# A change to a kernel

A Trainium2 kernel in raw Bass. Each change is traced through the code before it is run; then its result is given, and at the end why.

## The inputs

From the reference program:

~~~python
D_MODEL = 1024
BATCH = 1
SEQ = 1024
DEPTH = 1
DEC_BATCH = 8
DEC_SEQ = 1
PAST_LEN = 2048
PAGE_SIZE = 128
NSA_HEADS = 8
NSA_KV_HEADS = 2
NSA_HPG = NSA_HEADS // NSA_KV_HEADS
HEAD_DIM = 64
CMP_LEN = 32
CMP_STRIDE = 16
CMP_RATIO = CMP_LEN // CMP_STRIDE
CMP_HIDDEN = 256
SEL_BLOCK = 64
SEL_TOPK = 16
WINDOW = 512
Q_BLOCK = 128
SEL_BIG = 1e9
HG_HEADS = 4
HG_DK = 128
HG_DV = 128
HG_CHUNK = 64
REL_BUCKETS = 32
REL_MAX_DIST = 4096
D_FF = ((8 * D_MODEL // 3 + 127) // 128) * 128
CONV_W = 3
DN_ALPHA = (2.0 * DEPTH) ** 0.25
DN_BETA = (8.0 * DEPTH) ** -0.25
LN_EPS = 1e-5
NSA_QW = NSA_HEADS * HEAD_DIM
NSA_KVW = NSA_KV_HEADS * HEAD_DIM
HG_KW = HG_HEADS * HG_DK
HG_VW = HG_HEADS * HG_DV
IN_SIZES = (NSA_QW,) + (NSA_KVW,) * 6 + (3 * NSA_HEADS, HG_KW, HG_KW, HG_VW, HG_VW, 2 * D_MODEL)
D_IN = sum(IN_SIZES)
kernel_name = "nsa_hgrn2_parallel_deepnorm_adaln_step"
~~~

The reference program's inputs, by name, type and shape:

~~~text
x_prompt: float32 [1, 1024, 1024]
x_sample: float32 [8, 1, 1024]
cache_cmp_k: float32 [1, 160, 128, 2, 64]
cache_cmp_v: float32 [1, 160, 128, 2, 64]
cache_sel_k: float32 [1, 160, 128, 2, 64]
cache_sel_v: float32 [1, 160, 128, 2, 64]
cache_win_k: float32 [1, 8, 512, 2, 64]
cache_win_v: float32 [1, 8, 512, 2, 64]
state_hgrn: float32 [1, 8, 4, 128, 128]
state_ffn_conv: float32 [1, 8, 2, 2816]
page_table: int32 [8, 16]
c_prompt: float32 [1, 1024]
c_sample: float32 [8, 1024]
rel_table: float32 [32, 8]
hg_lower_bounds: float32 [2, 512]
w_ada: float32 [1, 1024, 6144]
b_ada: float32 [1, 6144]
w_in: float32 [1, 1024, 5400]
cmp_w1: float32 [1, 2, 2048, 256]
cmp_b1: float32 [1, 2, 256]
cmp_w2: float32 [1, 2, 256, 64]
cmp_b2: float32 [1, 2, 64]
cmp_pe: float32 [1, 2, 32, 64]
w_nsa_o: float32 [1, 512, 1024]
hg_norm_w: float32 [1, 128]
w_hg_o: float32 [1, 512, 1024]
w_out: float32 [1, 1024, 1024]
ln1_g: float32 [1, 1024]
ln1_b: float32 [1, 1024]
w_up: float32 [1, 1024, 2816]
w_gate: float32 [1, 1024, 2816]
conv_w: float32 [1, 3, 2816]
conv_b: float32 [1, 2816]
w_down: float32 [1, 2816, 1024]
ln2_g: float32 [1, 1024]
ln2_b: float32 [1, 1024]
~~~

## The kernel

This version passes the check below. Parts that the changes do not touch are left out, as marked.

~~~python
from contextlib import ExitStack
from collections import namedtuple
import math
import numpy as np
import concourse.bass as bass
from concourse import mybir
ALU = mybir.AluOpType
ACT = mybir.ActivationFunctionType
AX = mybir.AxisListType
F32 = mybir.dt.float32
F32R = mybir.dt.float32r
I32 = mybir.dt.int32
U32 = mybir.dt.uint32
P = 128
D = 1024
KD = D // P
L = 1024
# ... lines 18 to 21 left out
HEADS, KV, HD = 8, 2, 64
HPG = HEADS // KV
GD = KV * HD
STRIDE, CLEN = 16, 32
HID = 256
SELB = 64
TOPK = 16
# ... lines 29 to 34 stand in the diff
FF = 2816
FT = FF // P
EPS = 1e-5
ALPHA = 2.0 ** 0.25
BIG = 1e30
FLT_MIN = 2.0 ** -126
QSCALE = -(HD ** -0.5)
# ... lines 42 to 45 left out
SIZES = (HEADS * HD,) + (GD,) * 6 + (3 * HEADS, HH * DK, HH * DK, HH * DV, HH * DV, 2 * D)
# ... lines 47 to 51 left out
    half = BUCKETS // 2
# ... lines 53 to 88 left out
def build(nc, a, o):
# ... lines 90 to 92 left out
    def sem(name):
        if name in stores:
            return stores[name]
        held.append(nc.alloc_semaphore(name))
        return held[-1]
# ... lines 98 to 103 left out
    def sb(where, name, shape, dt=F32, side=None):
        return where.enter_context(nc.sbuf_tensor(name, shape, dt, side=side))
    with ExitStack() as ctx:
        PS = ctx.enter_context(nc.psum_tensor("PS", [P, 8, 512], F32))
# ... lines 108 to 119 left out
        low0 = (nc.sbuf_base + 31) // 32 * 32
        with ExitStack() as left:
            with ExitStack() as att:
                with ExitStack() as dec:
                    with ExitStack() as h:
# ... lines 125 to 127 left out
                        w0, wide = nc.sbuf_base + 4 * KD * 512, 2 * GD + 3 * HEADS
                        m["w_att"] = SplitWeights(nc, None, sem, "w_att", wide, (
# ... lines 130 to 140 left out
                        m["kcT"] = sb(dec, "kcT", [P, NB, NCD], side="right")
# ... lines 142 to 144 left out
                        m["rows"] = sb(dec, "cache_rows", [P, NB], I32, side="right")
                        cp = m["cp"] = {}
                        for name, shape, offset, dt in (
                                ("w1_or_ada0", [P, 2 * 8, HID], w0 - 4 * KD * 512, F32),
                                ("raw0", [P, STRIDE * GD], w0, F32), ("raw1", [P, STRIDE * GD], w0 + 24 * 4 * wide, F32),
                                ("raw2", [P, STRIDE * GD], w0 + 24 * 4 * wide + 4 * STRIDE * GD, F32),
# ... lines 151 to 166 stand in the diff
                        R, NF = NB * HEADS, PAST // SELB - 2
                        da = m["da"] = {}
                        def place(at_, *tiles):
                            for name, shape in tiles:
                                da[name] = nc.alloc_sbuf_tensor_at(name, shape, F32, offset=at_)
                                at_ += (4 * math.prod(shape[1:]) + 31) // 32 * 32
                        third = 4 * 8 * (2 * CH + 1)
                        for i, part in enumerate((0, 1, 3, 4)):
                            place(low0 + part * third, (f"VS{NB // 2 + i}", [P, STRIDE * GD]))
                        for i, part in enumerate((2, 5)):
                            place(low0 + part * third, (f"kw_raw{i}", [P, NB // 2, 4 * GD]))
                        place(low0 + 4 * 2 * 3 * 8 * (2 * CH + 1), ("vw_raw", [P, NB, 4 * GD]))
# ... lines 179 to 204 left out
            with hg:
                map0 = nc.sbuf_base
                def at(name, shape, offset, dt=F32):
# ... lines 208 to 220 left out
                project_hgrn(nc, a, o, m, PS, sem, at, nc.alloc_sbuf_tensor_at("scan_keep", [P, P], F32, offset=low_at))
# ... lines 222 to 228 left out
                hgrn_and_merge(nc, a, o, m, PS, sem, at)
# ... lines 230 to 234 left out
        def low(name, shape, offset, dt=F32):
# ... lines 236 to 238 left out
        for name, shape, offset in (("cw", [P, 4 * FT], low_at), ("decb", [P, FT, NB], low_at + 352), ("upl", [P, 2, FT], low_at + 1056)):
# ... lines 240 to 245 left out
class Count:
    def __init__(self, eng, sem, n=0):
        self.eng, self.sem, self.n = eng, sem, n
    def __call__(self, ins):
        self.n += 1
        ins.then_inc(self.sem, 1)
# ... lines 252 to 254 left out
    def then(self, ins):
        self(ins)
        self.wait()
LATE = (4, 5, 6, 7, 8, 9, 10, 11)
def modulation_and_norm(nc, a, o, m, PS, sem):
# ... lines 260 to 262 left out
    WR = 3
    w_in = [sem(f"m_w_in{i}") for i in range(WR)]
# ... lines 265 to 278 left out
    with ExitStack() as st:
        def sb(name, shape, dt=F32):
# ... lines 281 to 291 left out
        rows = [P] * NT + [NB]
# ... lines 293 to 334 left out
        def _(pe):
# ... lines 336 to 351 left out
            def rows_back(n):
                pe.wait_ge(row_read, n + 1)
                for j in range(4):
                    at = 9 * (4 * (n % 2) + j)
# ... lines 356 to 509 left out
EVENT_BANK = (6, 7, 1, 2, 3, 4, 5, 0)
FIRST = 4
# ... lines 512 to 514 left out
    def __init__(self, nc, st, sem, name, width, placed=None):
# ... lines 516 to 548 left out
def products(pe, PS, events, weights, mm_done, even_read, odd_read, h_in=()):
    unit = -1
    for e, (u, left, right, rows, cols) in enumerate(events):
# ... lines 552 to 564 left out
def project_attention(nc, a, o, m, PS, sem):
# ... lines 566 to 568 left out
    even_read, odd_read, kT_done, kT_read, stored = (sem("pa_" + x) for x in ("even_read", "odd_read", "kT_done", "kT_read", "stored"))
    cp = m["cp"]
    ptI, ptF, part, cpart, peR, b1R, peT, b1T, w2, b2k, b2v = (cp[x] for x in (
        "ptI", "ptF", "pagepart", "chunkpart", "pe_rows", "b1_rows", "peT", "b1T", "w2", "b2k", "b2v"))
    pt_in, small_in, idx_ready, sum_ready = (cp[x] for x in ("pages_in", "small_in", "idx_ready", "sum_ready"))
    with ExitStack() as st:
        UW = 2 * GD + 3 * HEADS
        units = [(Z_KC, 2 * GD), (Z_KS, 2 * GD), (Z_KW, UW), (Z_Q, 2 * GD), (Z_Q + P, 2 * GD)]
# ... lines 577 to 588 left out
        KVQ = 3 * (NT + 1)
# ... lines 590 to 594 left out
        def _(sp):
            sp.dma_start(m["h_hi_dram"][:, :, :], m["hTh"][:, :, :]).then_inc(spilled, 16)
            sp.dma_start(m["h_lo_dram"][:, :, :], m["hTl"][:, :, :]).then_inc(spilled, 16)
            for u, (z0, cols) in enumerate(units):
                if u < 2:
                    continue
                for s in range(2):
                    weights.room(sp, 2 * u + s)
                    if z0 < Z_KC:
                        wq = weights.raw[:, s, :, 0:cols].rearrange("p k (j g c) -> p k j g c", j=2, g=KV)
                        for g in range(KV):
                            for k in range(4):
                                src = w_dram[:, 4 * s + k, z0 + 256 * g:z0 + 256 * g + P].rearrange("p (j c) -> p j c", j=2)
# ... lines 608 to 620 left out
            for i in range(2):
                sp.dma_start(w2[:, i, :, :], a["cmp_w2"][0, i].rearrange("(h p) d -> p h d", p=P)).then_inc(small_in, 16)
            sp.wait_ge(even_read, (KVQ + 1) // 2)
            sp.wait_ge(odd_read, KVQ // 2)
# ... lines 625 to 643 left out
        def _(pe):
            unit = 0
            for e in range(FIRST, NEV):
                u, left, right, rows, cols = events[e]
# ... lines 648 to 650 left out
                if e >= 8:
                    pe.wait_ge(odd_read if e % 2 else even_read, e // 2 - 3)
# ... lines 653 to 659 left out
                product(pe, PS[0:rows, EVENT_BANK[e % 8], 0:cols], left, right, KD).then_inc(mm_done, 1)
            pe.wait_ge(even_read, (NEV + 1) // 2)
            pe.wait_ge(odd_read, len(events) // 2)
# ... lines 663 to 672 left out
        def read(eng, e, done):
            eng.wait_ge(mm_done, e + 1)
            r, cols = events[e][3:]
            src = PS[0:r, EVENT_BANK[e % 8], 0:cols]
            if eng is nc.scalar:
                ins = eng.activation(dst[e], src, ACT.Copy, scale=1.0 if e < KVQ else QSCALE)
            elif e < KVQ:
                ins = eng.tensor_copy(dst[e], src)
            else:
                ins = eng.tensor_scalar(dst[e], src, QSCALE, None, ALU.mult)
            ins.then_inc(done, 1)
        @block.scalar
        def _(act):
# ... lines 686 to 692 left out
            act.wait_ge(odd_read, KVQ // 2)
            act.wait_ge(even_read, (NEV + 1) // 2)
# ... lines 695 to 698 left out
        def _(pool):
# ... lines 700 to 703 left out
            pool.wait_ge(cp["w1_in0"], 16)
            w1 = cp["w1_or_ada0"]
            pool.tensor_tensor(cp["w1_sum"][:, :, :], w1[:, 0:8, :], w1[:, 8:16, :], ALU.add).then_inc(sum_ready, 1)
            pool.wait_ge(idx_ready, 2)
            pool.wait_ge(weights.lo_done, 2 * len(units))
            pages = a["cache_cmp_k"][0].rearrange("n (c s) g d -> (n c) (s g d)", s=STRIDE)
            for b in range(3):
                if b == 1:
                    pool.wait_ge(mm_done, ends[3])
                pool.indirect_dma_start(cp[f"raw{b}"][:, :], None, pages, bass.IndirectOffsetOnAxis(m["rows"][:, b:b + 1], 0))\
                    .then_inc(cp[f"raw_in{b}"], 16)
        @block.vector
        def _(v):
            for e in range(1, NEV, 2):
                if e == IDX:
# ... lines 719 to 721 left out
                    v.tensor_scalar(m["rows"][:, :], spare(e, P, 0, NB), 8.0, cpart[:, 0:1], ALU.mult, ALU.add).then_inc(idx_ready, 1)
# ... lines 723 to 730 left out
def compress_and_decode(nc, a, o, m, PS, sem):
    ident, kcT, vc, kcTp, vcp, Qz, Qd, qT, rowsI, kv, ksT, kwT, bg, cp, da = (m[x] for x in (
# ... lines 733 to 737 left out
    wa_in, wa_done, wa_read, wa_back, wa_added = (sem("cp_wa_" + x) for x in ("in", "done", "read", "back", "added"))
    caches = [a[x][0].rearrange("n (c s) g d -> (n c) (s g d)", s=STRIDE) for x in ("cache_cmp_k", "cache_cmp_v", "cache_sel_k", "cache_sel_v")]
    loads, units, items = [], [], []
    group = 0
    for which in range(2):
        for pr in (None,) + tuple(range(NB // 2)):
            mine = []
            for b in ((None,) if pr is None else (2 * pr, 2 * pr + 1)):
                mine.append(len(items))
                items.append((len(units), len(mine) - 1, None if b is None else len(loads), group))
                group += 2 if b is None else 4
                if b is not None:
                    loads.append((which, b))
            units.append((which, pr, tuple(mine)))
    NU, SEL0, SELG, NI = len(units), len(loads), group, len(items)
    loads += [(2, b + 4 * x) for b in range(NB // 2) for x in range(2)] + [(3, b) for b in range(4)]
    sel = [(None, None, SEL0 + k, SELG + 4 * k) for k in range(NB)]
    FIRST = (0, NU // 2)
    RING = 4
# ... lines 757 to 772 stand in the diff
        UP = slice(64, 64 + NTAB)
        tab, tab64, oh = da["tab"], da["tab64"][UP, :], da["oh"][UP, :]
        (blkmap, same, seqof, seqofT, headof, earlier, S, Z, SW, imp_ok, x3, mn, sm, coef, gd, PcT, imp, I, rank, smask, xn) = (da[x] for x in (
            "blkmap", "samegroup", "seqof", "seqof_t", "headof", "earlier", "S_sel", "first_scores", "S_win", "is_normal", "x3", "mins_dec",
            "sums_dec", "coef_dec", "gates_dec", "PcT", "imp", "imp_group", "rank_gt", "smask", "xn_dec"))
        SC = Z[:, 0:NCD]
        late_at = [u for u in range(NU) if units[u][1] is not None]
        def late_half(u):
            return int(u - 1 in FIRST)
        def late_weights(n):
            return wbuf[1 - n // (len(LATE) // 2)][:, :, :].rearrange("p (k x) n -> p k (x n)", x=2)
# ... lines 784 to 797 stand in the diff
            for n, ch in enumerate(LATE):
                if n == len(LATE) // 2:
                    sp.wait_ge(wa_done, n)
                    sp.dma_start(wbuf[1][:, :, :], a["cmp_w1"][0, 1].rearrange("(t p) n -> p t n", p=P)).then_inc(w_in[1], 16)
                    sp.wait_ge(l1_done, 2 * (NU // 2))
                elif n:
                    sp.wait_ge(wa_done, n)
                sp.dma_start(late_weights(n), wa_dram[:, :, 512 * ch:512 * ch + 512]).then_inc(wa_in, 16)
                sp.wait_ge(wa_in, 16 * (n + 1))
            sp.wait_ge(wa_done, len(LATE))
            sp.dma_start(tab[64:64 + BUCKETS, :], a["rel_table"][:, :]).then_inc(da["tab_in"], 16)
            sp.dma_start(oh[:, 0:PAST], a["c_oh_dec"][:, 0:PAST]).then_inc(da["far_oh_in"], 16)
            sp.dma_start(oh[:, PAST:], a["c_oh_dec"][:, PAST:]).then_inc(da["near_oh_in"], 16)
            sp.dma_start(da["seqof_t"][:, :], a["c_seqof_t"][:, :]).then_inc(da["small_in"], 16)
            sp.dma_start(da["seqof"][:, :], a["c_seqof"][:, :]).then_inc(da["small_in"], 16)
            sp.dma_start(da["headof"][:, :], a["c_headof"][:, :]).then_inc(da["small_in"], 16)
            sp.dma_start(da["blkmap"][:, :], a["c_blkmap"][:, :]).then_inc(da["rank_in"], 16)
# ... lines 815 to 820 stand in the diff
            decode.sync(sp)
        @block.gpsimd
        def _(pool):
            def load(n):
                which, b = loads[n]
                pool.indirect_dma_start(raw[n % RING][:, :], None, caches[which],
# ... lines 827 to 838 stand in the diff
                u, _, n, base = it
                if n is not None and n + RING < len(loads):
                    pool.wait_ge(tr_done, base + 4)
# ... lines 842 to 851 stand in the diff
                e = G - 3
                pe.wait_ge(odd_read if e % 2 else even_read, e // 2 + 1)
        def transposes(pe, it):
            u, _, n, base = it
            if n is None:
                z = GD * units[u][0]
# ... lines 858 to 864 left out
            for q in range(4):
                G = base + q
# ... lines 867 to 872 left out
        def _(pe):
# ... lines 874 to 882 left out
            def late_back(n):
# ... lines 884 to 886 left out
                last.then_inc(wa_back, 1)
            def layer1(u):
                which, pr, mine = units[u]
                nb, c, nc_ = shape(u)
                w = c // 2
                first = int(u in FIRST)
                wt = wbuf[which]
                pe.wait_ge(d1_done, mine[-1] + 1)
                pe.wait_ge(d2_done, mine[-1] + 1)
                pe.wait_ge(w_in[which], 16)
                pe.wait_ge(pe_ready, which + 1)
                for hh in range(2):
                    col = slice(P * hh, P * hh + P)
                    if u in late_at and hh == late_half(u):
# ... lines 901 to 916 stand in the diff
                nb, c, nc_ = shape(u)
                pe.wait_ge(gelu_done, 2 * u + 2)
                if u:
                    pe.wait_ge(l2_read, u)
                h = H[:, u % 2, :, 0:2 * nb * nc_].rearrange("p h (b g n) -> p h b g n", b=nb, g=KV)
                for g in range(KV):
                    if which == 0:
                        for hh in range(2):
                            last = pe.matmul(PS[HD * g:HD * g + HD, 6, 0:nb * nc_], w2[:, 0, hh, :], h[:, hh, :, g, :],
# ... lines 926 to 931 left out
                last.then_inc(l2_done, 1)
            def first_scores():
# ... lines 934 to 937 left out
                pe.wait_ge(m2_read, 2 * NU)
# ... lines 939 to 962 left out
            pe.wait_ge(summed, 2 * NU)
            pe.wait_ge(wa_added, len(LATE))
            pe.wait_ge(da["far_oh_in"], 16)
            for n in range(4):
                if n == 2:
                    pe.wait_ge(l2_read, NU)
                pe.matmul(PS[0:R, 4 + n, :], tab64, oh[:, 512 * n:512 * n + 512], start=True, stop=False)
            for p_ in range(NB // 2):
# ... lines 971 to 973 left out
                if p_ == 0:
                    pe.wait_ge(pc_ready, 1)
                    pe.transpose(PS[0:NCD, 3, 256:256 + R], SC, ident[0:R, 0:R]).then_inc(pcT_done, 1)
# ... lines 977 to 979 left out
                pe.wait_ge(even_read, read_to(sel[2 * p_ + 1]))
                pe.wait_ge(odd_read, read_to(sel[2 * p_ + 1]))
# ... lines 982 to 987 left out
                if p_ == 0:
                    pe.wait_ge(rank_in, 48)
                    pe.wait_ge(pcT_read, 1)
                    pe.matmul(PS[0:R, 3, 320:352], PcT[0:NCD, :], blkmap[:, :], start=True, stop=True).then_inc(imp_done, 1)
            decode.tensor(pe)
        def copy(eng, odd, d, s):
            return eng.tensor_copy(d, s) if odd else eng.activation(d, s, ACT.Copy)
        def read_chunks(eng, odd, done):
            for k, (u, i, n, base) in enumerate(items):
                w = shape(u)[1] // 2
                if u >= 2:
                    eng.wait_ge(l1_done, 2 * (u - 1))
                if n is None:
                    eng.wait_ge(tr_done, base + odd + 1)
                    for g in range(KV):
# ... lines 1003 to 1009 stand in the diff
                for half in range(2):
# ... lines 1011 to 1019 stand in the diff
            for k, (_, _, n, base) in enumerate(sel):
                if k < 4:
                    eng.wait_ge(l1_done, 2 * NU)
                else:
                    eng.wait_ge(sc_done, k // 2 - 1)
                for half in range(2):
                    q = 2 * half + odd
                    eng.wait_ge(tr_done, base + q + 1)
                    copy(eng, odd, keys(k)[:, 512 * q:512 * q + 512], PS[:, (base + q) % 3, :]).then_inc(done, 1)
                yield k
        @block.scalar
        def _(act):
            def gelu(u):
                which = units[u][0]
                nb, c, nc_ = shape(u)
                for hh in range(2):
# ... lines 1036 to 1042 stand in the diff
                        if n:
                            act.wait_ge(wa_back, n)
                        act.activation(arow[:, :], PS[:, 7, :], ACT.Copy).then_inc(wa_read, 1)
                    act.wait_ge(summed, 2 * u + hh + 1)
                    act.wait_ge(hb_ready, 2 * which + hh + 1)
                    act.activation(H[:, u % 2, hh, 0:2 * nb * nc_], H[:, u % 2, hh, 0:2 * nb * nc_], ACT.Gelu_apprx_tanh,
                                   bias=hb[:, which, hh:hh + 1]).then_inc(gelu_done, 1)
            u = 0
            for k in read_chunks(act, 0, even_read):
                if u + 1 < NU and k == units[u + 1][2][-1]:
# ... lines 1053 to 1055 left out
            for k in read_keys(act, 0, even_read):
                if k == 1:
                    act.wait_ge(mins, 1)
                    act.activation(SC, SC, ACT.Exp, bias=mn[:, 0:1], scale=-1.0, accum_out=sm[:, 0:1]).then_inc(exps, 1)
            decode.scalar(act)
        @block.vector
        def _(v):
            own = Count(v, dve)
            for g in range(KV):
                r = slice(HD * g, HD * g + HD)
                q = qT[r, :, L:T].rearrange("p j b -> p b j")
                v.tensor_copy(Qz[r, :].rearrange("p (b n) -> p b n", n=72)[:, :, 4 * g:4 * g + 4], q)
                v.tensor_copy(Qd[r, :].rearrange("p (b n) -> p b n", n=8)[:, :, 4 * g:4 * g + 4], q).then_inc(q_ready, 1)
# ... lines 1069 to 1078 stand in the diff
                v.tensor_tensor(e[:, :, c], e[:, :, c], od[:, :, c], ALU.subtract).then_inc(d1_done, 1)
            def sums(u, hh):
                which = units[u][0]
                nb, c, nc_ = shape(u)
                w = c // 2
                v.wait_ge(m2_read, 2 * u + hh + 1)
                if u >= 2:
                    v.wait_ge(l2_done, u - 1)
                if u in FIRST:
                    own.then(v.tensor_tensor(hb0[:, which, hh:hh + 1], PS[:, 4 + hh, 2 * w:2 * w + 1], b1T[:, 2 * which + hh:2 * which + hh + 1], ALU.add))
# ... lines 1089 to 1095 stand in the diff
            def out(u):
                which, pr, mine = units[u]
                nb, c, nc_ = shape(u)
                v.wait_ge(l2_done, u + 1)
                if which == 0:
                    d = kcTp[:, 0:NCP] if pr is None else kcT[:, 2 * pr:2 * pr + 2, :]
                    s = PS[:, 6, 0:nb * nc_]
                    s = s if pr is None else s.rearrange("p (b n) -> p b n", b=nb)
                    v.tensor_scalar(d, s, b2k[:, 0:1], None, ALU.add).then_inc(l2_read, 1)
                else:
                    d = vcp[0:NCP, :].unsqueeze(1) if pr is None else vc[0:NCD, 2 * pr:2 * pr + 2, :]
                    s = PS[0:nc_, 6, 0:nb * GD].rearrange("p (b n) -> p b n", b=nb)
                    b2 = b2v[0:nc_].rearrange("p g d -> p (g d)").unsqueeze(1).to_broadcast([nc_, nb, GD])
                    v.tensor_tensor(d, s, b2, ALU.add).then_inc(l2_read, 1)
            def late(u):
                if u in late_at:
                    n = late_at.index(u)
                    t0 = 4 * LATE[n]
                    v.wait_ge(wa_back, n + 1)
# ... lines 1115 to 1164 left out
            for k in read_keys(v, 1, odd_read):
                if k == 1:
                    first_softmax()
                if k == 3:
                    v.wait_ge(pcT_done, 1)
                    v.tensor_copy(PcT[0:NCD, :], PS[0:NCD, 3, 256:256 + R]).then_inc(pcT_read, 1)
# ... lines 1171 to 1187 left out
def decode_attention(nc, a, o, m, PS, sem):
    ident, kv, vc, Qz, rowsI, oT, da, cp = (m[x] for x in ("ident", "kv", "vc", "Qz", "rows", "oT", "da", "cp"))
# ... lines 1190 to 1202 left out
    v_in = [(cp[f"raw_in{b}"], 16 * ((2 * NB + NB) // 4 + 1)) if b < 4 else (sem(f"da_v_in{b}"), 16) for b in range(NB)]
# ... lines 1204 to 1211 left out
    (KwT, vw, seqof, S, Z, SW, x3, mn, sm, coef, gd, smask, PT, PTw, PcgT, XnT, xn, oR) = (da[x] for x in (
         "KwT", "vw_raw", "seqof", "S_sel", "first_scores", "S_win", "x3", "mins_dec", "sums_dec", "coef_dec", "gates_dec", "smask",
         "PT_dec", "PTw_dec", "PcgT", "XnT", "xn_dec", "o_rows_dec"))
    SC = Z[:, 0:NCD]
    def sync(sp):
# ... lines 1217 to 1221 left out
        for g in range(KV):
            h = HPG * g
            sp.dma_start(toep[:, g, 0:W_TOEP], bass.AP(rev, h * NREV, [[1, P], [1, W_TOEP]])).then_inc(toep_in, 16)
            sp.dma_start(toep[:, g, W_TOEP:], bass.AP(rev, h * NREV + R_TOEP, [[1, P], [1, W_WTOEP]])).then_inc(toep_in, 16)
# ... lines 1226 to 1323 left out
    def vector(v):
        own = Count(v, dve)
# ... lines 1326 to 1364 left out
        for g in range(KV):
            r = slice(HD * g, HD * g + HD)
            src = PS[r, 7, 0:2 * P].rearrange("p (b h) -> p b h", h=32)[:, :, HPG * g:HPG * g + HPG]
            v.tensor_copy(oT[r, :, L:T], src.rearrange("p b j -> p j b")).then_inc(o_done, 1)
    return Programs(sync, gpsimd, tensor, scalar, vector)
def prompt_attention(nc, a, o, m, PS, sem):
# ... lines 1371 to 1396 left out
    w_in, w_high, w_low = (sem("pt_w_" + x) for x in ("in", "high", "low"))
    toep_in, h_in = [sem("pt_toep_in0"), sem("pt_toep_in1")], sem("pt_h_in")
    with ExitStack() as st:
        def sb(name, shape, dt=F32):
# ... lines 1401 to 1407 left out
        S_, W_, C_ = 0, L, L + WIN + P
        SW = L + WIN + 2 * P
        S = sb("scores", [P, 2, KV, SW])
# ... lines 1411 to 1455 left out
        def _(pe):
# ... lines 1457 to 1459 left out
            def full_scores(n):
                i = steps[n][1]
                keys = P * (i + 1)
# ... lines 1463 to 1471 left out
            def near_scores(n):
                i = steps[n][1]
                w0, nw = P * window(i)[0], P * len(window(i))
# ... lines 1475 to 1486 left out
            def transposes(n, g):
# ... lines 1488 to 1490 left out
                for G in of[n, g]:
                    bank_free(G)
                    for k, (kind, key) in enumerate(groups[G][1]):
# ... lines 1494 to 1496 left out
                        at = {"s": S_ + P * key, "w": W_ + P * (key - window(i)[0]), "c": C_}[kind]
                        last = pe.transpose(PS[:, 4 + G % 3, P * k:P * k + P], S[:, n % 2, g, at:at + P], ident[:, :])
                    last.then_inc(tr_done, 1)
            def coefficient_columns(n):
                G = spread_at[n]
# ... lines 1502 to 1507 left out
            def values(n):
                i = steps[n][1]
                G = of[n, 1].stop
# ... lines 1511 to 1538 left out
        def copy(eng, d, s):
            return eng.activation(d, s, ACT.Copy) if eng is nc.scalar else eng.tensor_copy(d, s)
        def copy_groups(eng, n, g, odd, done):
            for G in of[n, g]:
                if G % 2 != odd:
                    continue
                at, mine = groups[G]
# ... lines 1546 to 1549 left out
        def copy_columns(eng, n, odd, done):
            G = spread_at[n]
# ... lines 1552 to 1557 left out
        def _(act):
            def exponential(n, g, x, c, cols):
                act.activation(S[:, n % 2, g, c:c + cols], S[:, n % 2, g, c:c + cols], ACT.Exp, bias=mn[:, n % 2, x, g:g + 1],
                               scale=-1.0, accum_out=sm[:, n % 2, x, g:g + 1]).then_inc(exp_done, 1)
# ... lines 1562 to 1590 left out
        def _(v):
# ... lines 1592 to 1627 left out
            def outputs(n):
                v.wait_ge(pv_done, n + 1)
                G = spread_at[n]
# ... lines 1631 to 1655 left out
def project_hgrn(nc, a, o, m, PS, sem, at, keep):
# ... lines 1657 to 1659 left out
    E, X, nref, scan_done = m["E"], m["X"], m["nref"], sem("ph_scan_done")
    diff_done, exp_done, mul_done, mulq_done, nref_ready = (m["hp"][x] for x in ("diff_done", "exp_done", "mul_done", "mulq_done", "nref_ready"))
    mm_done, even_read, odd_read, lb_in, lb_mm, lb_ready, lb_exp, dve, sig_done, f_ready, ln_done = (sem("ph_" + x) for x in (
        "mm_done", "even_read", "odd_read", "lb_in", "lb_mm", "lb_ready", "lb_exp", "dve", "sig_done", "f_ready", "ln_done"))
    with ExitStack() as st:
# ... lines 1665 to 1669 left out
        units = [Z_GH, Z_GH + P] + [z + 256 * i for z, i in ((Z_FH, 0), (Z_FH, 1), (Z_QH, 0), (Z_QH, 1), (Z_GH, 1), (Z_IH, 0), (Z_IH, 1))]
# ... lines 1671 to 1703 left out
        def _(pe):
            def high_passes(e):
                u, left, right, rows, cols = events[e]
# ... lines 1707 to 1710 left out
            def low_pass(e):
                u, left, right, rows, cols = events[e]
# ... lines 1713 to 1731 left out
            for e in range(6, NEV):
                u, left, right, rows, cols = events[e]
# ... lines 1734 to 1785 left out
        def _(v):
            own = Count(v, dve)
            def first_difference(J):
# ... lines 1789 to 1792 left out
                ins = v.tensor_tensor(e1, b1, ref, ALU.subtract)
# ... lines 1794 to 1849 left out
def first_decays(act, E, lf, nref, h, slot=0):
    for c in range(NT):
        k, q, middle = P * c, P * c + 64, P * c + 63
        act.activation(E[:, slot, k:k + 64], lf[:, h, k:k + 64], ACT.Exp, bias=lf[:, h, middle:middle + 1], scale=-1.0)
        last = act.activation(E[:, slot, q:q + 64], lf[:, h, q:q + 64], ACT.Exp, bias=nref[:, h, c:c + 1])
    return last
def hgrn_and_merge(nc, a, o, m, PS, sem, at):
    ident, iv, ss, qh, kk, lf, fd, qd, kd, eend, S, epsc, ohT = (m[x] for x in (
        "ident", "iv", "ss", "qh", "kk", "lf", "fd", "qd", "kd", "eend", "state", "epsc", "ohT"))
    G, G1, oh, ol, branch = m["mix"], m["G1"], m["hTh"], m["h_low"], (m["oT"], m["ohT"])
# ... lines 1860 to 1872 left out
    o_hi, o_low, mm_done, first, second, mixed = (sem("mx_" + x) for x in ("o_hi", "o_low", "mm_done", "first", "second", "mixed"))
# ... lines 1874 to 1877 left out
    with ExitStack() as st:
        E, X = m["E"], m["X"]
# ... lines 1880 to 1892 left out
        NG = 2 * D // 256
        NU = NG + D // 256
# ... lines 1895 to 2009 left out
        def _(pe):
# ... lines 2011 to 2035 left out
            for h in range(HH + 1):
                for w in range(9):
                    if h < HH:
                        J = 9 * h + w
                        U = 7 * h + max(w - 2, 0)
# ... lines 2041 to 2145 left out
        def _(act):
# ... lines 2147 to 2172 left out
            for J in range(9 * (HH + 1)):
# ... lines 2174 to 2176 left out
                if h and w == 0:
# ... lines 2178 to 2180 left out
                    U = 7 * (h - 1) + 6
# ... lines 2182 to 2236 left out
        def _(v):
            own = Count(v, dve)
            def diff(J):
                h, w = divmod(J, 9)
                products_done(v, J - 3)
                b0, b1 = pair_halves(lf[:, h, 0:L], w)
                e0, e1 = pair_halves(E[:, J % 3], w)
                ref = b0[:, :, (64 >> w) - 1:64 >> w].to_broadcast([P, NT << w, 64 >> w])
                own(v.tensor_tensor(e0, ref, b0, ALU.subtract))
                v.tensor_tensor(e1, b1, ref, ALU.subtract).then_inc(diff_done, 1)
                own.wait()
# ... lines 2248 to 2257 left out
            def pick(h, w):
# ... lines 2259 to 2269 left out
                U = 7 * h + u
# ... lines 2271 to 2358 left out
        for i, (wt, ht) in enumerate(((w[:, 0], hh), (w[:, 0], hl), (w[:, 1], hh))):
# ... lines 2360 to 2377 left out
    rows = [P if t < NT else NB for t in seq]
# ... lines 2379 to 2612 left out
        own = Count(v, dve)
# ... lines 2614 to 2712 left out
HALF, QUART, TOK = T // 2, T // 4, L // 2
LAST_SUM = GROUPS + 7 * UNITS
ACT_BLOCKS, DOWN_BLOCKS = 7, FT // 2
def ffn(nc, a, o, m, PS, sem, low, before):
# ... lines 2717 to 2721 left out
    X, Y, Z = (PS[:, 2 * s:2 * s + 2, 0:QUART] for s in range(3))
# ... lines 2723 to 2730 left out
    with ExitStack() as st:
# ... lines 2732 to 2749 left out
        mv, sd, nb = low("mv3", [P, 2, 2], 141888), low("sd3", [P, 2], 141920), low("minus_mean", [P, 2], 141952)
        one = low("prompt_row_f", [NB + 1, P], 142016)
        act_dram = nc.dram_tensor("act_blocks", [ACT_BLOCKS, P, NP, TOK], F32)
        sum_dram = nc.dram_tensor("w_down_blocks", [4, P, NP, 512], F32)
# ... lines 2754 to 3705 left out
~~~

## The check

Each version is built for the chip and then run in the instruction-level simulator with its race detector on. The run must end, and the outputs must be finite and agree with the reference within bounds. A version can fail by a data race, a semaphore race, a deadlock, NaN or inf, wrong values, a read of memory that it has not written, or a refusal by the build. The simulator fills memory that was never written with NaN and refuses most reads of bytes that still belong to an earlier tile. The race detector takes semaphore waits and drains, with what follows from them, as order. Queue order serves between TensorE's matmuls and transposes, except in the row-tile case below; on another engine it does not order a compute instruction's write after an earlier compute instruction's read, whatever the distance. It also counts as data races, when nothing orders them, two engines on one PSUM bank and 32-partition quadrant, reads included; two matmuls from different row tiles of one tiling mode into one bank and quadrant; and two Pool instructions in which different Q7 cores both read or both write the same 16 partitions, the cores being counted from each operand's start partition. A wait on an engine's compute instruction covers its earlier compute instructions. Most reads of SBUF or PSUM bytes last written under another tensor's name are refused, padding included.

## Change 1, to the kernel above

~~~diff
--- before.py
+++ after.py
@@ -29,6 +29,8 @@
 WIN = 512
 CH = 128
 NCD = CH - 1
+TRI = (NCD + 2) // 3
+XN = 8 * 4 * (4 * TRI - 1)
 NCP = L // STRIDE - 1
 BUCKETS, MAXDIST = 32, 4096
 HH, DK, DV = 4, 128, 128
@@ -151,16 +153,23 @@
                                 ("w1_sum", [P, 8, HID], w0 + 40 * 4 * wide, F32)):
                             cp[name] = nc.alloc_sbuf_tensor_at(name, shape, dt, offset=offset)
                         small_at = w0 + 40 * 4 * wide + 4 * 8 * HID
-                        for name, shape, dt in (("w2", [P, 2, 2, HD], F32), ("pe_rows", [32, P], F32), ("b1_rows", [4, P], F32),
-                                                ("peT", [P, 32], F32), ("b1T", [P, 4], F32), ("b2k", [P, 1], F32), ("b2v", [P, KV, HD], F32),
+                        for name, shape, dt in (("w2", [P, 2, 2, HD], F32), ("peT", [P, 32], F32), ("b1T", [P, 4], F32),
+                                                ("b2k", [P, 1], F32), ("b2v", [P, KV, HD], F32), ("hid_bias", [P, 2, 2], F32),
+                                                ("hid_bias_half", [P, 2, 2], F32), ("pe_rows", [32, P], F32), ("b1_rows", [4, P], F32),
                                                 ("ptI", [16, NB], I32), ("ptF", [16, NB], F32), ("pagepart", [16, P], F32),
-                                                ("chunkpart", [P, 1], F32), ("middle", [P, 2, 2 * CH], F32), ("hid_bias", [P, 2, 2], F32),
-                                                ("hid_bias_half", [P, 2, 2], F32), ("ada_rows_late", [P, 512], F32)):
+                                                ("chunkpart", [P, 1], F32)):
+                            if name == "pe_rows":
+                                cp["w1_diff_late"] = nc.alloc_sbuf_tensor_at("w1_diff_late", [P, 6, HID], F32, offset=small_at)
                             cp[name] = nc.alloc_sbuf_tensor_at(name, shape, dt, offset=small_at)
                             small_at += (4 * math.prod(shape[1:]) + 31) // 32 * 32
                         cp["raw3"] = nc.alloc_sbuf_tensor_at("raw3", [P, STRIDE * GD], F32, offset=w0 + 8 * 4 * wide)
                         cp["H"] = nc.alloc_sbuf_tensor_at("H", [P, 2, 2, 4 * NCD], F32, offset=w0 + 8 * 4 * wide + 4 * STRIDE * GD)
-                        cp["XT"] = nc.alloc_sbuf_tensor_at("XT", [P, 2, 3, 8, 2 * CH + 1], F32, offset=low0)
+                        for x, offset in enumerate((w0 + 8 * 4 * wide + 4 * STRIDE * GD + 4 * 16 * NCD, w0 + 24 * 4 * wide + 2 * 4 * STRIDE * GD)):
+                            cp[f"w1_diff{x}"] = nc.alloc_sbuf_tensor_at(f"w1_diff{x}", [P, 1, HID], F32, offset=offset)
+                        cp["XT"] = nc.alloc_sbuf_tensor_at("XT", [P, 2, XN], F32, offset=low0)
+                        cp["keys"] = nc.alloc_sbuf_tensor_at("keys_T", [P, 2, 3, 8 * (2 * CH + 1)], F32, offset=low0)
+                        cp["middle"] = nc.alloc_sbuf_tensor_at("middle", [P, 5 * 4 * TRI], F32, offset=low0 + 4 * 2 * XN)
+                        cp["ada_rows_late"] = nc.alloc_sbuf_tensor_at("ada_rows_late", [P, 512], F32, offset=low0 + 4 * (2 * XN + 20 * TRI + 4))
                         cp["w1_or_ada1"] = nc.alloc_sbuf_tensor_at("w1_or_ada1", [P, 2 * 8, HID], F32, offset=low0 + 4 * 2 * 3 * 8 * (2 * CH + 1))
                         for x in ("w1_in0", "w1_in1", "small_in", "pages_in", "raw_in0", "raw_in1", "raw_in2", "raw_in3", "idx_ready", "sum_ready"):
                             cp[x] = sem("cp_" + x)
@@ -757,16 +766,18 @@
     w_in, sum_ready = [cp["w1_in0"], cp["w1_in1"]], cp["sum_ready"]
     raw_in = [cp[f"raw_in{i}"] for i in range(RING)]
     (pe_ready, hb_ready, q_ready, tr_done, even_read, odd_read, d1_done, d2_done,
-     l1_done, m2_read, summed, gelu_done, l2_done, l2_read, dve) = (sem("cp_" + x) for x in (
+     l1_done, m2_read, summed, gelu_done, l2_done, l2_read, dve, diff_ready) = (sem("cp_" + x) for x in (
          "pe_ready", "hb_ready", "q_ready", "tr_done", "even_read", "odd_read", "d1_done", "d2_done",
-         "l1_done", "m2_read", "summed", "gelu_done", "l2_done", "l2_read", "dve"))
+         "l1_done", "m2_read", "summed", "gelu_done", "l2_done", "l2_read", "dve", "diff_ready"))
     sc_done, ranked = da["sc_done"], da["ranked"]
     decode = decode_attention(nc, a, o, m, PS, sem)
     landed = [16 * (n // RING + 1) for n in range(len(loads))]
     with ExitStack() as st:
         HALF = CH // 2
+        N3 = 4 * TRI
         M3 = 4 * HALF + 1
         raw = [cp[f"raw{i}"] for i in range(RING)]
+        wdiff = [(cp["w1_diff0"], 0, 1), (cp["w1_diff1"], 1, 1), (cp["w1_diff_late"], 2, 6)]
         X, wsum, m2, w2, H, peT, b1T, hb, hb0, b2k, b2v, arow = (cp[x] for x in (
             "XT", "w1_sum", "middle", "w2", "H", "peT", "b1T", "hid_bias", "hid_bias_half", "b2k", "b2v", "ada_rows_late"))
         wbuf = [cp["w1_or_ada0"], cp["w1_or_ada1"]]
@@ -784,14 +795,26 @@
         block = st.enter_context(nc.Block())
         def shape(u):
             return (1, NCP + 1, NCP) if units[u][1] is None else (2, CH, NCD)
+        def pairs(u, x):
+            n = 2 * (NCP + 1) + 1
+            return X[:, u % 2, 8 * n * x:8 * n * x + 8 * n].rearrange("p (j n) -> p j n", n=n)
+        def thirds(u, x):
+            n, at = 4 * (TRI - (x == 3)), 8 * 4 * TRI * x
+            return X[:, u % 2, at:at + 8 * n].rearrange("p (j n) -> p j n", n=n)
+        def diff(j):
+            return wdiff[min(j, 2)][0][:, max(j - 2, 0), :]
+        def subtract_weights(pool, w1):
+            for d, j, n in wdiff:
+                last = pool.tensor_tensor(d[:, :, :], w1[:, j:j + n, :], w1[:, 8 + j:8 + j + n, :], ALU.subtract)
+            last.then_inc(diff_ready, 1)
         def evens(u):
-            return X[:, u % 2, 0], shape(u)[1] // 2
+            return pairs(u, 0), shape(u)[1] // 2
         def read_to(it):
             return (it[3] + (2 if it[2] is None else 4)) // 2
         def odds(u):
-            return X[:, u % 2, 1], shape(u)[1] // 2
+            return pairs(u, 1), shape(u)[1] // 2
         def keys(k):
-            return X[:, k // 2 % 2, k % 2].rearrange("p j n -> p (j n)")[:, 0:STRIDE * P]
+            return cp["keys"][:, k // 2 % 2, k % 2, 0:STRIDE * P]
         @block.sync
         def _(sp):
             wa_dram = a["w_ada"][0].rearrange("(k p) n -> p k n", p=P)
@@ -815,6 +838,8 @@
             sp.dma_start(da["samegroup"][:, :], a["c_samegroup"][:, :]).then_inc(da["rank_in"], 16)
             sp.dma_start(da["earlier"][:, :], a["c_earlier"].to_broadcast(da["earlier"].shape)).then_inc(da["rank_in"], 16)
             sp.wait_ge(l1_done, 2 * NU)
+            sp.wait_ge(summed, 2 * NU)
+            sp.wait_ge(wa_back, len(LATE))
             for x in range(2):
                 sp.dma_start(da[f"kw_raw{x}"][:, :, :], a["cache_win_k"][0, 4 * x:4 * x + 4].rearrange("b (p s) g d -> p b (s g d)", s=4)).then_inc(da["kw_in"], 16)
             sp.dma_start(da["vw_raw"][:, :, :], a["cache_win_v"][0].rearrange("b (p s) g d -> p b (s g d)", s=4)).then_inc(da["vw_in"], 16)
@@ -827,12 +852,17 @@
                                         bass.IndirectOffsetOnAxis(rowsI[:, b:b + 1], 0)).then_inc(raw_in[n % RING], 16)
             def later_difference(it):
                 u, i = it[:2]
+                pool.wait_ge(even_read, read_to(it))
+                pool.wait_ge(odd_read, read_to(it))
+                if units[u][1] is not None:
+                    d0, d1 = (thirds(u, x)[:, :, 2 * i * TRI:2 * (i + 1) * TRI].rearrange("p j (g m) -> p j g m", g=KV) for x in range(2))
+                    d = thirds(u, 3)[:, :, 2 * i * (TRI - 1):2 * (i + 1) * (TRI - 1)].rearrange("p j (g m) -> p j g m", g=KV)
+                    pool.tensor_tensor(d, d1[:, :, :, 0:TRI - 1], d0[:, :, :, 1:TRI], ALU.subtract).then_inc(d2_done, 1)
+                    return
                 (e, w), (od, _) = evens(u), odds(u)
                 c = slice(2 * i * w, 2 * i * w + 2 * w)
                 e, od = (x[:, :, c].rearrange("p j (g m) -> p j g m", g=KV) for x in (e, od))
-                d = X[:, u % 2, 2, :, 2 * i * (w - 1):2 * (i + 1) * (w - 1)].rearrange("p j (g m) -> p j g m", g=KV)
-                pool.wait_ge(even_read, read_to(it))
-                pool.wait_ge(odd_read, read_to(it))
+                d = pairs(u, 2)[:, :, 2 * i * (w - 1):2 * (i + 1) * (w - 1)].rearrange("p j (g m) -> p j g m", g=KV)
                 pool.tensor_tensor(d, e[:, :, :, 1:w], od[:, :, :, 0:w - 1], ALU.subtract).then_inc(d2_done, 1)
             load(RING - 1)
             for it in items + sel:
@@ -842,10 +872,14 @@
                     load(n + RING)
                 if u is not None:
                     later_difference(it)
+                if u == FIRST[0]:
+                    pool.wait_ge(w_in[0], 16)
+                    subtract_weights(pool, wbuf[0])
                 if u == FIRST[1]:
                     pool.wait_ge(w_in[1], 16)
                     pool.wait_ge(l1_done, 2 * (NU // 2))
                     pool.tensor_tensor(wsum[:, :, :], wbuf[1][:, 0:8, :], wbuf[1][:, 8:16, :], ALU.add).then_inc(sum_ready, 1)
+                    subtract_weights(pool, wbuf[1])
             decode.gpsimd(pool)
         def bank_free(pe, G):
             if G >= 3:
@@ -901,16 +935,29 @@
                         late_rows(late_at.index(u))
                     if u:
                         pe.wait_ge(summed, 2 * (u - 1) + hh + 1)
-                    n1, n3 = 2 * nb * w + first, 2 * nb * (w - 1) + first
-                    for j in range(8):
-                        pe.matmul(PS[:, 4 + hh, 0:n1], wt[:, j, col], X[:, u % 2, 0, j, 0:n1], start=j == 0, stop=j == 7)
-                    for j in range(8):
-                        pe.matmul(PS[:, 4 + hh, M3:M3 + n3], wt[:, 8 + j, col], X[:, u % 2, 2, j, 0:n3], start=j == 0, stop=j == 7)
-                    pe.wait_ge(sum_ready, which + 1)
-                    if u or hh:
+                    if pr is None:
+                        n1, n3 = 2 * nb * w + first, 2 * nb * (w - 1) + first
+                        for j in range(8):
+                            pe.matmul(PS[:, 4 + hh, 0:n1], wt[:, j, col], pairs(u, 0)[:, j, 0:n1], start=j == 0, stop=j == 7)
+                        for j in range(8):
+                            pe.matmul(PS[:, 4 + hh, M3:M3 + n3], wt[:, 8 + j, col], pairs(u, 2)[:, j, 0:n3], start=j == 0, stop=j == 7)
+                        pe.wait_ge(sum_ready, which + 1)
+                        if u or hh:
+                            pe.wait_ge(m2_read, 2 * u + hh)
+                        for j in range(8):
+                            last = pe.matmul(PS[:, 3, 0:2 * nb * w], wsum[:, j, col], pairs(u, 1)[:, j, 0:2 * nb * w], start=j == 0, stop=j == 7)
+                    else:
+                        for j in range(8):
+                            pe.matmul(PS[:, 4 + hh, 0:N3], wt[:, j, col], thirds(u, 0)[:, j, :], start=j == 0, stop=j == 7)
+                        for j in range(8):
+                            pe.matmul(PS[:, 4 + hh, N3:2 * N3 - 4], wt[:, 8 + j, col], thirds(u, 3)[:, j, :], start=j == 0, stop=j == 7)
+                        pe.wait_ge(diff_ready, which + 1)
+                        pe.wait_ge(sum_ready, which + 1)
                         pe.wait_ge(m2_read, 2 * u + hh)
-                    for j in range(8):
-                        last = pe.matmul(PS[:, 3, 0:2 * nb * w], wsum[:, j, col], X[:, u % 2, 1, j, 0:2 * nb * w], start=j == 0, stop=j == 7)
+                        for j in range(8):
+                            pe.matmul(PS[:, 3, 0:N3], wsum[:, j, col], thirds(u, 1)[:, j, :], start=j == 0, stop=j == 7)
+                        for j in range(8):
+                            last = pe.matmul(PS[:, 3, N3:2 * N3], diff(j)[:, col], thirds(u, 2)[:, j, :], start=j == 0, stop=j == 7)
                     last.then_inc(l1_done, 1)
             def layer2(u):
                 which, pr, mine = units[u]
@@ -1003,7 +1050,9 @@
                         rows = PS[HD * g:HD * g + HD, (base + odd) % 3, :].rearrange("p (m x j y) -> p y x j m", x=2, j=8, y=2)
                         for y in range(2):
                             m0 = g * w + odd * w // 2
-                            ins = copy(eng, odd, X[HD * y:HD * y + HD, u % 2, 0:2, :, m0:m0 + w // 2], rows[:, y])
+                            n = 2 * (NCP + 1) + 1
+                            d = X[HD * y:HD * y + HD, u % 2, 0:16 * n].rearrange("p (x j n) -> p x j n", x=2, j=8)
+                            ins = copy(eng, odd, d[:, :, :, m0:m0 + w // 2], rows[:, y])
                     ins.then_inc(done, 1)
                     yield k
                     continue
@@ -1011,9 +1060,12 @@
                     G = base + 2 * half + odd
                     eng.wait_ge(tr_done, G + 1)
                     for g in range(KV):
-                        src = PS[HD * g:HD * g + HD, G % 3, :].rearrange("p (j n) -> p j n", n=P)[:, :, 0:2 * w].rearrange("p j (m x) -> p j x m", x=2)
-                        d = X[HD * odd:HD * odd + HD, u % 2, 0:2, 4 * half:4 * half + 4, (2 * i + g) * w:(2 * i + g + 1) * w]
-                        ins = copy(eng, odd, d.rearrange("p x j m -> p j x m"), src)
+                        src = PS[HD * g:HD * g + HD, G % 3, :]
+                        d = X[HD * odd:HD * odd + HD, u % 2, :]
+                        at = d.offset + 4 * half * N3 + (2 * i + g) * TRI
+                        for x, nx, nm in ((0, 2, TRI), (2, 1, TRI - 1)):
+                            ins = copy(eng, odd, bass.AP(d.tensor, at + 8 * N3 * x, [list(d.ap[0]), [N3, 4], [8 * N3, nx], [1, nm]]),
+                                       bass.AP(src.tensor, src.offset + x, [list(src.ap[0]), [P, 4], [1, nx], [3, nm]]))
                     ins.then_inc(done, 1)
                 yield k
         def read_keys(eng, odd, done):
@@ -1036,7 +1088,10 @@
                     act.wait_ge(l1_done, 2 * u + hh + 1)
                     if u:
                         act.wait_ge(summed, 2 * (u - 1) + hh + 1)
-                    act.activation(m2[:, hh, 0:nb * c], PS[:, 3, 0:nb * c], ACT.Copy).then_inc(m2_read, 1)
+                    if units[u][1] is None:
+                        act.activation(m2[:, 2 * N3 * hh:2 * N3 * hh + nb * c], PS[:, 3, 0:nb * c], ACT.Copy).then_inc(m2_read, 1)
+                    else:
+                        act.activation(m2[:, 2 * N3 * hh:2 * N3 * hh + 2 * N3], PS[:, 3, 0:2 * N3], ACT.Copy, scale=0.5).then_inc(m2_read, 1)
                     if u in late_at and hh == late_half(u):
                         n = late_at.index(u)
                         act.wait_ge(wa_done, n + 1)
@@ -1069,10 +1124,19 @@
             def bias_columns(which):
                 b = FIRST[which] % 2
                 w = shape(FIRST[which])[1] // 2
-                v.tensor_copy(X[:, b, 0, :, 2 * w], peT[:, 16 * which:16 * which + 8])
-                v.tensor_copy(X[:, b, 2, :, 2 * (w - 1)], peT[:, 16 * which + 8:16 * which + 16]).then_inc(pe_ready, 1)
+                v.tensor_copy(pairs(b, 0)[:, :, 2 * w], peT[:, 16 * which:16 * which + 8])
+                v.tensor_copy(pairs(b, 2)[:, :, 2 * (w - 1)], peT[:, 16 * which + 8:16 * which + 16]).then_inc(pe_ready, 1)
             def first_difference(k):
                 u, i = items[k][:2]
+                if units[u][1] is not None:
+                    d0, d1, d2 = (thirds(u, x)[:, :, 2 * i * TRI:2 * (i + 1) * TRI] for x in range(3))
+                    own.then(v.memset(d2[:, :, TRI - 1::TRI], 0.0))
+                    v.wait_ge(even_read, read_to(items[k]))
+                    v.wait_ge(d2_done, k + 1)
+                    own(v.tensor_tensor(d0, d0, d2, ALU.subtract))
+                    own.then(v.tensor_tensor(d1, d1, d2, ALU.add))
+                    v.scalar_tensor_tensor(d2, d2, 2.0, d1, ALU.mult, ALU.subtract).then_inc(d1_done, 1)
+                    return
                 (e, w), (od, _) = evens(u), odds(u)
                 c = slice(2 * i * w, 2 * i * w + 2 * w)
                 v.wait_ge(d2_done, k + 1)
@@ -1089,7 +1153,18 @@
                     v.tensor_tensor(hb[:, which, hh:hh + 1], PS[:, 4 + hh, M3 + 2 * (w - 1):M3 + 2 * (w - 1) + 1],
                                     hb0[:, which, hh:hh + 1], ALU.add).then_inc(hb_ready, 1)
                 h = H[:, u % 2, hh, 0:2 * nb * nc_].rearrange("p (b n) -> p b n", n=nc_)
-                mid = m2[:, hh, 0:nb * c].rearrange("p (b m) -> p b m", m=w)
+                if units[u][1] is not None:
+                    plus, minus, both = (m2[:, N3 * x:N3 * x + N3] for x in (2 * hh, 2 * hh + 1, 4))
+                    p4, m4, b4 = (x.rearrange("p (b m) -> p b m", m=TRI) for x in (plus, minus, both))
+                    if u:
+                        v.wait_ge(summed, 2 * u + hh)
+                    own.then(v.tensor_tensor(both, plus, minus, ALU.add))
+                    v.tensor_tensor(h[:, :, 0::3], PS[:, 4 + hh, 0:N3].rearrange("p (b m) -> p b m", m=TRI), b4, ALU.add)
+                    v.tensor_tensor(h[:, :, 1::3], p4[:, :, 0:TRI - 1], m4[:, :, 0:TRI - 1], ALU.subtract)
+                    v.tensor_tensor(h[:, :, 2::3], b4[:, :, 0:TRI - 1], PS[:, 4 + hh, N3:2 * N3 - 4].rearrange("p (b m) -> p b m", m=TRI - 1),
+                                    ALU.subtract).then_inc(summed, 1)
+                    return
+                mid = m2[:, 2 * N3 * hh:2 * N3 * hh + nb * c].rearrange("p (b m) -> p b m", m=w)
                 v.tensor_tensor(h[:, :, 0::2], PS[:, 4 + hh, 0:nb * c].rearrange("p (b m) -> p b m", m=w), mid, ALU.add)
                 v.tensor_tensor(h[:, :, 1::2], PS[:, 4 + hh, M3:M3 + 2 * nb * (w - 1)].rearrange("p (b m) -> p b m", m=w - 1),
                                 mid[:, :, 0:w - 1], ALU.add).then_inc(summed, 1)
~~~

### Trace

1. Diff hunks in order.
 - Constants: TRI = 129//3 = 43, XN = 8·4·171 = 5472.
 - Allocation: small tiles reordered; `w1_diff_late` laid over `pe_rows` onward; `w1_diff0` and `w1_diff1` new; `XT` becomes flat [P,2,5472]; `keys_T`, `middle`, `ada_rows_late` placed in the low0 region.
 - Semaphore `diff_ready`; views `pairs`, `thirds`, `diff`; helper `subtract_weights`.
 - sync: two added waits before the `kw_raw` loads.
 - Pool: new `later_difference` branch and two `subtract_weights` calls.
 - PE `layer1`: four product groups for batch units, banks 4+hh and 3.
 - `read_chunks`: copies split by residue modulo 3.
 - ACT `gelu`: `middle` filled with scale 0.5.
 - DVE: `bias_columns`, `first_difference`, `sums`.

2. Space. `thirds` starts at 0, 1376, 2752 and 4128 floats; the last has 8·168 = 1344 and ends at 5472 = XN. `pairs`: n = 129, 3·1032 = 3096, inside. The two buffers end at 10944, `middle` (860) at 11804, `ada_rows_late` from 11808 to 12320; `w1_or_ada1` starts at 12336. All are disjoint. With wide = 280, H ends at w0 + 8960 + 8192 + 8128 = 25280, `w1_diff0` ends at 26304, raw1 starts at 26880. raw2 ends at 43264, `w1_diff1` at 44288, `w1_sum` starts at 44800. The small area was 7520 B; now 1792 + 6144 = 7936 B, 416 more. `small_at` itself ends at 1792 + 1632 = 3424; any use of it in the omitted allocation lines cannot be traced.

3. `w1_diff_late` covers pe_rows, b1_rows, ptI, ptF, pagepart and chunkpart. Is one still read? Those names are unpacked in `project_attention`; of the small tiles, the compress unpacking takes only w2, peT, b1T and the bias tiles, which sit below it. Its first write is Pool's in the later function's block. No printed reader remains.

4. Is the arithmetic a true identity? Take chunks x0 = 3m, x1, x2, x3 = 3m+3 and weights g0, g1. `d0 - d2` gives x0−x2, times g0. Pool's fourth gives x1−x3, times g1. `d1 + d2` meets g0+g1. Then 2·x2 − (x1+x2) = x2−x1 meets g0−g1. The scale 0.5 makes plus and minus halves. plus+minus = x1g1 + x2g0; adding the first product gives x0g0 + x1g1. plus−minus = x1g0 + x2g1. both minus the fourth = x2g0 + x3g1. All three outputs agree.

5. Index ends. For x = 0 the copy reads chunks 3m and 3m+1, m to 42, so 126 and 127; for x = 2, m to 41, chunk 125. Column 42 of `d2` is zeroed by the memset, standing for chunk 128 in output 126, whose true sum uses only chunks 126 and 127. h has 127 columns: `0::3` has 43, `1::3` and `2::3` have 42 each; operands are 43, TRI−1 and TRI−1. Destination stride N3 = 172 over j and 8·172 over x matches `thirds`. Source and destination are partition plus [4, nx, nm] and agree; the partition step is taken from `ap[0]`.

6. DVE ordering in `first_difference`. Are its own odd-half copies seen, given that the Trainium skill's VectorE page says consecutive ops may read stale? It waits `d2_done >= k+1`; Pool's increment follows its `odd_read` and `even_read` waits, so copies by both engines precede, and Pool has finished reading d0 and d1 before they are overwritten. The memset has `own.then`; d0 and d1 close with `own.then` before d2 is rewritten. Hence all three in-place writes are ordered.

7. Does the memset hit a buffer PE still reads? At u = 2, `read_chunks` on DVE waits `l1_done >= 2`; at u = 9, `l1_done >= 16`, unit 7's end. The call site is omitted, but it needs item k's copy. ACT's x = 2 runs of 42 columns miss columns 42 and 85, so neither writer touches the other's bytes.

8. Differenced weights. Pool writes set 0 after item 0; PE's first use, u = 1, waits `diff_ready >= 1`. Set 1: Pool waits `w_in[1]` and `l1_done >= 10`, the end of u = 4, then overwrites; u = 6 waits for 2. sync overwrites `wbuf[0]` with late weights only after `l1_done >= 10`, which lies behind diff_ready 1. No cycle: unit 5 needs `sum_ready` 2, produced before the second subtraction, and needs no diff. Each Pool operand starts at partition 0, in SBUF.

9. PE banks. Bank 4+hh takes 0:172 and 172:340, bank 3 takes 0:172 and 172:344, all within 512. The second `start` clears bits of a finished group, which the PSUM page states leaves data. Bank 4+hh is guarded by `summed 2(u-1)+hh+1`, bank 3 by `m2_read 2u+hh`.

10. `middle`. ACT fills 344·hh to 344·hh+344 after `summed 2(u-1)+hh+1`; for u = 1, hh = 0 that is 1, and unit 0's hh = 1 half at 344..408 is untouched. `both` at 688..860 is shared by hh; DVE waits `summed 2u+hh`, all earlier sums, before rewriting it, and `own.then` precedes the reads. Each tensor_tensor has one PSUM input. gelu waits `summed`, which rides the last of the three H writes.

11. Overlays. `keys_T` slots end at floats 2048, 4104, 8216 and 10272, below `middle`, and are written after `l1_done >= 20`; PE's d1 and d2 waits put DVE and Pool uses of XT before that. Columns read as keys are the 2048 written under that name. `kw_raw1` at 10280..12336 covers `middle` and `ada_rows_late`; the added `summed >= 20` and `wa_back >= 8` close both.

12. Bias columns. Unit 5's buffer is 1; `pairs` places column 64 in group 0 and column 62 in group 2, past the data copied. That buffer's earlier user is unit 3, as before; at u = 5 `read_chunks` on DVE waits `l1_done >= 8`, unit 3's end, and the call site is omitted.

13. Forecast: no fault found in the printed lines. The riskiest new access is DVE's in-place rewriting of d0, d1 and d2, closed by `v.wait_ge(d2_done, k + 1)` and the `own.then` calls. What remains is omitted placement that might meet the 416 added bytes or the smaller `small_at`.

Verdict before the run: it passes the check (chance of passing: 82 in 100).

### Result

The version passed the check. It also gave the right result on a Trainium2 chip.

## Why change 1 passed

A near version failed with a data race:

~~~text
RaceCondition: Single-core race (core 0)
WRITE(w1_diff_1794) without proper synchronization with prior op READ(peT_578) which is DVE instruction #107, but this WRITE is only synchronized with DVE instructions through #106.
Prior Instruction I-4226 : DVE TensorCopy out=[dt.float32@XT_592_set+64:[[12336, 128], [257, 8]]] in=[dt.float32@peT_578_set:[[32, 128], [1, 8]]] 
Current Instruction I-1856 :  PL TensorTensor wait:S[cp_w1_in0]>=16 out=[dt.float32@w1_diff_1794_set:[[2048, 128], [1, 2048]]] in=[dt.float32@w1_or_ada0_570_set:[[4096, 128], [1, 2048]], dt.float32@w1_or_ada0_570_set+2048:[[4096, 128], [1, 2048]]] op=AluOpType.subtract  update:S[cp_diff_ready]++1
~~~

From that version to this one (the hunks that bear on the fault; 8 others are left out):

~~~diff
--- before.py
+++ after.py
@@ -153,14 +154,21 @@
                             cp[name] = nc.alloc_sbuf_tensor_at(name, shape, dt, offset=offset)
                         small_at = w0 + 40 * 4 * wide + 4 * 8 * HID
-                        for name, shape, dt in (("w2", [P, 2, 2, HD], F32), ("pe_rows", [32, P], F32), ("b1_rows", [4, P], F32),
-                                                ("peT", [P, 32], F32), ("b1T", [P, 4], F32), ("b2k", [P, 1], F32), ("b2v", [P, KV, HD], F32),
+                        for name, shape, dt in (("w2", [P, 2, 2, HD], F32), ("peT", [P, 32], F32), ("b1T", [P, 4], F32),
+                                                ("b2k", [P, 1], F32), ("b2v", [P, KV, HD], F32), ("hid_bias", [P, 2, 2], F32),
+                                                ("hid_bias_half", [P, 2, 2], F32), ("pe_rows", [32, P], F32), ("b1_rows", [4, P], F32),
                                                 ("ptI", [16, NB], I32), ("ptF", [16, NB], F32), ("pagepart", [16, P], F32),
-                                                ("chunkpart", [P, 1], F32), ("middle", [P, 2, 12 * TRI], F32), ("hid_bias", [P, 2, 2], F32),
-                                                ("hid_bias_half", [P, 2, 2], F32), ("ada_rows_late", [P, 512], F32)):
+                                                ("chunkpart", [P, 1], F32)):
+                            if name == "pe_rows":
+                                cp["w1_diff_late"] = nc.alloc_sbuf_tensor_at("w1_diff_late", [P, 6, HID], F32, offset=small_at)
                             cp[name] = nc.alloc_sbuf_tensor_at(name, shape, dt, offset=small_at)
                             small_at += (4 * math.prod(shape[1:]) + 31) // 32 * 32
                         cp["raw3"] = nc.alloc_sbuf_tensor_at("raw3", [P, STRIDE * GD], F32, offset=w0 + 8 * 4 * wide)
                         cp["H"] = nc.alloc_sbuf_tensor_at("H", [P, 2, 2, 4 * NCD], F32, offset=w0 + 8 * 4 * wide + 4 * STRIDE * GD)
-                        cp["XT"] = nc.alloc_sbuf_tensor_at("XT", [P, 2, 3 * 8 * (2 * CH + 1)], F32, offset=low0)
+                        for x, offset in enumerate((w0 + 8 * 4 * wide + 4 * STRIDE * GD + 4 * 16 * NCD, w0 + 24 * 4 * wide + 2 * 4 * STRIDE * GD)):
+                            cp[f"w1_diff{x}"] = nc.alloc_sbuf_tensor_at(f"w1_diff{x}", [P, 1, HID], F32, offset=offset)
+                        cp["XT"] = nc.alloc_sbuf_tensor_at("XT", [P, 2, XN], F32, offset=low0)
+                        cp["keys"] = nc.alloc_sbuf_tensor_at("keys_T", [P, 2, 3, 8 * (2 * CH + 1)], F32, offset=low0)
+                        cp["middle"] = nc.alloc_sbuf_tensor_at("middle", [P, 5 * 4 * TRI], F32, offset=low0 + 4 * 2 * XN)
+                        cp["ada_rows_late"] = nc.alloc_sbuf_tensor_at("ada_rows_late", [P, 512], F32, offset=low0 + 4 * (2 * XN + 20 * TRI + 4))
                         cp["w1_or_ada1"] = nc.alloc_sbuf_tensor_at("w1_or_ada1", [P, 2 * 8, HID], F32, offset=low0 + 4 * 2 * 3 * 8 * (2 * CH + 1))
                         for x in ("w1_in0", "w1_in1", "small_in", "pages_in", "raw_in0", "raw_in1", "raw_in2", "raw_in3", "idx_ready", "sum_ready"):
@@ -770,5 +778,5 @@
         M3 = 4 * HALF + 1
         raw = [cp[f"raw{i}"] for i in range(RING)]
-        wdiff = nc.alloc_sbuf_tensor_at("w1_diff", [P, 8, HID], F32, offset=m["toep_at"])
+        wdiff = [(cp["w1_diff0"], 0, 1), (cp["w1_diff1"], 1, 1), (cp["w1_diff_late"], 2, 6)]
         X, wsum, m2, w2, H, peT, b1T, hb, hb0, b2k, b2v, arow = (cp[x] for x in (
             "XT", "w1_sum", "middle", "w2", "H", "peT", "b1T", "hid_bias", "hid_bias_half", "b2k", "b2v", "ada_rows_late"))
@@ -789,9 +797,15 @@
             return (1, NCP + 1, NCP) if units[u][1] is None else (2, CH, NCD)
         def pairs(u, x):
-            n = 2 * CH + 1
+            n = 2 * (NCP + 1) + 1
             return X[:, u % 2, 8 * n * x:8 * n * x + 8 * n].rearrange("p (j n) -> p j n", n=n)
         def thirds(u, x):
-            n = 4 * TRI
-            return X[:, u % 2, 8 * n * x:8 * n * x + 8 * n].rearrange("p (j n) -> p j n", n=n)
+            n, at = 4 * (TRI - (x == 3)), 8 * 4 * TRI * x
+            return X[:, u % 2, at:at + 8 * n].rearrange("p (j n) -> p j n", n=n)
+        def diff(j):
+            return wdiff[min(j, 2)][0][:, max(j - 2, 0), :]
+        def subtract_weights(pool, w1):
+            for d, j, n in wdiff:
+                last = pool.tensor_tensor(d[:, :, :], w1[:, j:j + n, :], w1[:, 8 + j:8 + j + n, :], ALU.subtract)
+            last.then_inc(diff_ready, 1)
         def evens(u):
             return pairs(u, 0), shape(u)[1] // 2
@@ -860,10 +875,10 @@
                 if u == FIRST[0]:
                     pool.wait_ge(w_in[0], 16)
-                    pool.tensor_tensor(wdiff[:, :, :], wbuf[0][:, 0:8, :], wbuf[0][:, 8:16, :], ALU.subtract).then_inc(diff_ready, 1)
+                    subtract_weights(pool, wbuf[0])
                 if u == FIRST[1]:
                     pool.wait_ge(w_in[1], 16)
                     pool.wait_ge(l1_done, 2 * (NU // 2))
                     pool.tensor_tensor(wsum[:, :, :], wbuf[1][:, 0:8, :], wbuf[1][:, 8:16, :], ALU.add).then_inc(sum_ready, 1)
-                    pool.tensor_tensor(wdiff[:, :, :], wbuf[1][:, 0:8, :], wbuf[1][:, 8:16, :], ALU.subtract).then_inc(diff_ready, 1)
+                    subtract_weights(pool, wbuf[1])
             decode.gpsimd(pool)
         def bank_free(pe, G):
@@ -943,5 +958,5 @@
                             pe.matmul(PS[:, 3, 0:N3], wsum[:, j, col], thirds(u, 1)[:, j, :], start=j == 0, stop=j == 7)
                         for j in range(8):
-                            last = pe.matmul(PS[:, 3, N3:2 * N3], wdiff[:, j, col], thirds(u, 2)[:, j, :], start=j == 0, stop=j == 7)
+                            last = pe.matmul(PS[:, 3, N3:2 * N3], diff(j)[:, col], thirds(u, 2)[:, j, :], start=j == 0, stop=j == 7)
                     last.then_inc(l1_done, 1)
             def layer2(u):
~~~

The place most easily broken is where the weight differences lie. Pool writes them after item 0, while `bias_columns` still has to read `peT`, and Pool waits on nothing that follows that DVE read.

The near version put all eight in one tile, `wdiff = nc.alloc_sbuf_tensor_at("w1_diff", [P, 8, HID], F32, offset=m["toep_at"])`. The message gives the pair: Pool's subtract into `w1_diff_1794`, waiting `cp_w1_in0>=16`, and DVE instruction #107, which copies `peT_578` into `XT` column 64. Pool is ordered only through #106. So that tile shared bytes with live `peT`; the value of `toep_at` is not printed.

The passing version keeps the same Pool timing and removes the overlap. The small tiles are reordered so that `peT`, `b1T`, `b2k`, `b2v` and both bias tiles end 1792 B from the first one, and `if name == "pe_rows":` starts `w1_diff_late` there. It covers `pe_rows`, `b1_rows` and the page tiles, unpacked in `project_attention`. The other two blocks take gaps after `H` and after `raw2`.

The deciding rule, from the message and the check, is that a write over bytes another engine reads needs an order. Here the difference tiles no longer share a byte with `peT`.

The trace in hindsight. The forecast was right, and step 3 decided it: the overlay begins above `peT` and the bias tiles, with no printed reader left of `pe_rows` and the tiles after it. Step 2 supports it with the 1792 B start and the gaps for the two small blocks.

Step 11 is false where it says `kw_raw1` "at 10280..12336": the tile is 4·512 = 2048 floats, so it ends at 12328. It still covers `ada_rows_late`, which ends at 12320, so the two added waits are still needed. Step 10 is loose where it says that each `tensor_tensor` has one PSUM input: of the four in the new branch of `sums`, two read one PSUM operand and two read none, so none reads two and its conclusion stands.

The result settles the doubts on the 416 added bytes and the smaller `small_at`. Steps 2, 7 and 12 lean in part on omitted lines, as they say. Step 13 names the in-place DVE writes as riskiest; the near run points to placement.

To carry over. When a new scratch tile is laid at a fixed offset over older tiles, list each older tile's last reader by byte range, and check that the new writer either waits for that reader or shares no byte with it.
